# A change to a kernel

A Trainium2 kernel in raw Bass. Each change is traced through the code before it is run; then its result is given, and at the end why.

## The inputs

From the reference program:

~~~python
D_MODEL = 1024
BATCH = 1
SEQ = 1024
DEPTH = 1
N_MIXERS = 2
POOL_EXPAND = 2
D_POOL = POOL_EXPAND * D_MODEL
POOL_WINDOWS = (2, 4, 8, 16)
N_POOL_GROUPS = len(POOL_WINDOWS)
POOL_GROUP = D_POOL // N_POOL_GROUPS
HEAD_DIM = 64
N_HEADS = D_MODEL // HEAD_DIM
N_KV = 4
HPG = N_HEADS // N_KV
D_ATT = N_HEADS * HEAD_DIM
D_KV = N_KV * HEAD_DIM
N_BRANCH = 3
CMP_BLOCK = 32
CMP_STRIDE = 16
CMP_HIDDEN = 4 * HEAD_DIM
SEL_BLOCK = 64
SEL_TOPN = 8
WINDOW = 256
Q_BLOCK = 64
NSA_SPLITS = (D_ATT, D_KV, D_KV, D_KV, D_KV, D_KV, D_KV, D_ATT, N_BRANCH * N_HEADS)
NSA_VALUE_SLOTS = (2, 4, 6)
D_NSA_IN = sum(NSA_SPLITS)
N_POOL_LAYERS = (DEPTH + N_MIXERS - 1) // N_MIXERS
N_NSA_LAYERS = DEPTH // N_MIXERS
DN_ALPHA = (2.0 * DEPTH) ** 0.25
DN_BETA = (8.0 * DEPTH) ** -0.25
LN_EPS = 1e-5
NEG_INF = -1e30
FORCE_SCORE = 1e9
DEPTH_2 = 2
GRID_W = 64
CTX_LEN = 256
N_HEADS_2 = D_MODEL // HEAD_DIM
A_KV_HEADS = 4
A_GROUPS = N_HEADS_2 // A_KV_HEADS
A_WINDOW = 128
A_BLOCK = 128
def setup_inputs(seed=0):
    out = dict(first_inputs(seed))
    for name, value in second_inputs(seed + 1).items():
        if name != "x":
            out[name + "_2"] = value
    return out
def setup_inputs(seed=0):
    import zlib
    import numpy as np
    out = dict(_drawn_inputs(seed))
    spreads = {}
    factors = {'ln_b': 2.734,
     'pool_scale': 79.561,
     'b_ada_2': 8.0,
     'a_sink_2': 44.691,
     'b_rel_bias_2': 4.474,
     'ctx_2': 2.864}
    for name, (base, spread) in spreads.items():
        noise = np.random.default_rng([zlib.crc32(name.encode()), seed]).standard_normal(out[name].shape)
        drawn = base * np.exp(spread * noise) if base else spread * noise
        out[name] = __import__('jax').numpy.asarray(drawn.astype(out[name].dtype))
    for name, factor in factors.items():
        out[name] = (out[name] * factor).astype(out[name].dtype)
    return out
~~~

## The kernel

This version passes the check below. Parts that the changes do not touch are left out, as marked.

~~~python
from collections import namedtuple
from contextlib import ExitStack
import numpy as np
import concourse.bass as bass
from concourse import mybir
F32 = mybir.dt.float32
F32R = mybir.dt.float32r
ALU = mybir.AluOpType
ACT = mybir.ActivationFunctionType
P = 128
D = 1024
S = 1024
C = 256
TC = S + C
KT = D // P
HALF = 512
UNIT = KT * P
HD = 64
HEADS = 16
PAIRS = HEADS // 2
Q_SCALE = HD ** -0.5
LN_EPS = 1e-5
ALPHA_1 = 2.0 ** 0.25
ALPHA_2 = 4.0 ** 0.25
MASKED = -1e30
NO_MAX = 3e38
SLOTS = 4
GROUPS = 4
WINDOWS = (2, 4, 8, 16)
PAD = 16
W_SLOTS = 3
L1_UNITS = 14
L1_CHUNKS = 8 * 2 + 2 * 4 + 4 * 4
ADA_UNITS = 48
OUT_AGAIN = ((0, 1, 3, 4, 5, 6, 7), (3, 4, 5, 6, 7))
OUT_UNITS = tuple(KT + len(again) for again in OUT_AGAIN)
L1_LAST = (GROUPS - 1) * L1_UNITS
A_UNIT = GROUPS * L1_UNITS + 4
AO_UNIT = A_UNIT + 20
B_UNIT = AO_UNIT + OUT_UNITS[0]
BO_UNIT = B_UNIT + 4 * PAIRS
ALL_UNITS = BO_UNIT + OUT_UNITS[1]
UNIT_SRC = list(range(GROUPS * L1_UNITS)) + list(range(L1_LAST + 10, L1_LAST + 14))
UNIT_SRC += range(GROUPS * L1_UNITS, GROUPS * L1_UNITS + 20 + KT)
A_OUT = UNIT_SRC[-1] + 1 - KT
UNIT_SRC += [A_OUT + o for o in OUT_AGAIN[0]] + list(range(A_OUT + KT, A_OUT + KT + 4 * PAIRS + KT))
UNIT_SRC += [A_OUT + KT + 4 * PAIRS + o for o in OUT_AGAIN[1]]
assert len(UNIT_SRC) == ALL_UNITS
LAT_CHUNKS = [(0, HALF), (HALF, HALF)]
ALL_CHUNKS = LAT_CHUNKS + [(S, C)]
MOD_ORDER = ((2, 0, 1), (0, 2, 1))
MODS = tuple([(ch, k) for ch in order for k in range(KT)] for order in MOD_ORDER)
# ... lines 53 to 58 stand in the diff
ROWS = S // GRID
BAND = P // ROWS
LAT_KEYS = 3 * P
KEYS = LAT_KEYS + C
KEY_TILES = KEYS // P
TAB = 2 * ROWS - 1
TAB_RUN = (ROWS - 1) * TAB + ROWS + BAND
BIAS_FIRST = (0, -1, -1)
MASK_AT = (0, 2 * P, 5 * P)
B_BUILDS = 3
LAST_BIAS_USE = (0, 6, 7)
CTX_TILE = S // P
TILES = (CTX_TILE + 1, S // P)
TILE0 = (0, PAIRS * TILES[0])
STEP0 = tuple(2 * t for t in TILE0)
B_STEPS = 2 * TILES[1]
V_TILE, V_TURNS, V_TILES = (0, 3), (2, 2), (S // P + C // P, S // P + C // P)
STAGED = PAIRS - 2
A_PLAN = [[("k", 0), ("q", 0), ("v", 0), ("g", 0), ("t", 0)], [("q", 1), ("g", 1)], [("q", 2), ("k", 1), ("g", 2)],
          [("q", 3), ("v", 1), ("g", 3)]] + [[("q", j), ("g", j)] for j in range(4, PAIRS)]
B_PLAN = [[(kind, 0) for kind in "qkvgt"]] + [[(kind, j) for kind in "vqkg"] for j in range(1, PAIRS)]
PLANS = (A_PLAN, B_PLAN)
ROPES = [part for stage in A_PLAN for part in stage if part[0] in "qk"]
A_START = [("k", 2), ("q", 2), ("k", 0), ("v", 2), ("q", 0), ("v", 0), ("k", 1), ("q", 1), ("v", 1)]
A_START += [("g", 0), ("t", 0), ("t", 1), ("g", 1), ("g", 2), ("t", 2)]
B_START = [("q", 0), ("k", 0), ("v", 0), ("k", 2), ("v", 2), ("q", 1), ("k", 1), ("v", 1), ("g", 0)]
B_START += [("t", 0), ("t", 1), ("g", 1), ("t", 2)]
STARTS = (A_START, B_START)
Chunk = namedtuple("Chunk", "index kind pair n unit t0 tn k0 steps")
def lay_out(layer, unit, index):
    turns = [(0, 4), (4, 4), (8, 2)]
    stages = []
    for stage in PLANS[layer]:
        row = []
        for kind, pair in stage:
            if kind == "t":
                row += [Chunk(0, kind, pair, n, None, t0, tn, 0, tn) for n, (t0, tn) in enumerate(turns)]
            else:
# ... lines 97 to 137 left out
CHUNKS = tuple({part: sorted((c for c in row if (c.kind, c.pair) == part), key=lambda c: c.n)
                for row, stage in zip(rows, plan) for part in stage} for rows, plan in zip(STAGES, PLANS))
# ... lines 140 to 186 left out
Y_FIRST = (((0, HALF), (S, C)), ((0, HALF),))
# ... lines 188 to 201 left out
class Chain:
    def __init__(self, eng, sem):
        self.eng, self.sem, self.base = eng, sem, 0
    def __call__(self, ins):
        ins.then_inc(self.sem, 1)
        self.base += 1
        self.eng.wait_ge(self.sem, self.base)
def build(nc, a):
    ctx = ExitStack()
    sems = {}
    def sem(name):
        sems[name] = ctx.enter_context(nc.semaphore(name))
        return sems[name]
# ... lines 215 to 238 left out
    stats = sb("stats", [P, ROW_SLOTS, 12])
    mean_var = sb("mean_var", [P, ROW_SLOTS, 2])
    neg_mean = sb("neg_mean", [P, ROW_SLOTS])
    rstd = sb("rstd", [P, ROW_SLOTS])
    var_eps = sb("var_eps", [P, ROW_SLOTS])
    minus_half = sb("minus_half", [P, 1])
    neg_max = sb("neg_max", [P, SLOTS, 2])
    row_sum = sb("row_sum", [P, SLOTS, 2])
# ... lines 247 to 263 left out
    c_in = sb("c_in", [P, 2, D], offset=g_at + 3 * 4 * (PAD + S))
# ... lines 265 to 273 left out
    u_tmp = sb("u_tmp", [P, MOD_SLOTS, HALF], offset=after_u)
    x_hat = sb("x_hat", [P, 2, D], offset=after_u + 8192)
    res = sb("res", [P, 2, TC], offset=after_u + 16384)
    out_tile = sb("out_tile", [P, OUT_SLOTS, D], offset=after_u + 49152)
    g_row = sb("g_row", [P, D], offset=after_u + 40960)
    b_row = sb("b_row", [P, D], offset=after_u + 45056)
# ... lines 280 to 317 left out
    bias = sb("bias", [P, 2, B_BUILDS, KEYS])
    tab = [sb(f"tab{h}", [P, ROWS, TAB], offset=ada_at + 4 * h * ROWS * TAB) for h in range(2)]
    b_mask = sb("b_mask", [P, 7 * P])
    psum = ctx.enter_context(nc.psum_tensor("psum", [P, 8 * HALF], F32))
    def bank(n, count=1):
        return psum[:, n * HALF:(n + count) * HALF]
    pj = [bank(6), bank(7)]
    ps_first = [bank(4), bank(5)]
    ps_score = [bank(0, 2), bank(2, 2)]
    ps_pt = [bank(4), bank(5)]
    ps_rows = [bank(2 * n, 2) for n in range(ROW_SLOTS)]
    ps_back = bank(4, 2)
    c_silu = [bank(2 * who, 2) for who in range(2)]
    ada_products = bank(4, 2)
    residual = [nc.dram_tensor(f"residual{n}", [KT, P, TC if n == 0 else S], F32, kind="Internal").ap()
                for n in range(2)]
    staged = [nc.dram_tensor(f"staged{n}", [STAGED, P, TC if n == 0 else S], F32, kind="Internal").ap()
              for n in range(2)]
    w_loaded = [sem(f"w_loaded{n}") for n in range(W_SLOTS)]
    w_hi_done, w_split = sem("w_hi_done"), sem("w_split")
    ada_loaded, ada_done = sem("ada_loaded"), sem("ada_done")
    last_done = sem("last_done")
    pj_done, pj_free = sem("pj_done"), [sem("pj_free0"), sem("pj_free1")]
    const_loaded, ctx_loaded = sem("const_loaded"), sem("ctx_loaded")
    x_loaded = [sem(f"x_loaded{k}") for k in range(KT)]
    u_first = sem("u_first")
    x_hi_done, x_split, x_scaled, c_ready = sem("x_hi_done"), sem("x_split"), sem("x_scaled"), sem("c_ready")
    u_used, m_split, g_hi_done, g_split = sem("u_used"), sem("m_split"), sem("g_hi_done"), sem("g_split")
    ln_var, ln_rstd = sem("ln_var"), sem("ln_rstd")
    ln_turned, ln_scaled, ln_norm, ln_back, ln_stored = sem("ln_turned"), sem("ln_scaled"), sem("ln_norm"), sem("ln_back"), sem("ln_stored")
    par_ready = sem("par_ready")
    t_done, t_free = sem("t_done"), sem("t_free")
    mod_done, mod_split = sem("mod_done"), sem("mod_split")
    res_ready, res_stored = sem("res_ready"), sem("res_stored")
    res_loaded = [sem("res_loaded0"), sem("res_loaded1")]
    early_loaded = sem("early_loaded")
    rope_loaded, mask_loaded, rows_loaded = sem("rope_loaded"), sem("mask_loaded"), sem("rows_loaded")
    rope_turned, rope_scaled = sem("rope_turned"), sem("rope_scaled")
    rope_added, rows_hi = sem("rope_added"), sem("rows_hi")
    q_split, k_split, b_hi_done = sem("q_split"), sem("k_split"), sem("b_hi_done")
    tab_loaded, bias_ready = sem("tab_loaded"), sem("bias_ready")
    score_done, logit_done, prob_done = sem("score_done"), sem("logit_done"), sem("prob_done")
    rec_done, prob_scaled = sem("rec_done"), sem("prob_scaled")
    pt_done, pt_act, pt_dve = sem("pt_done"), sem("pt_act"), sem("pt_dve")
    pv_done, gate_tanh, gated = sem("pv_done"), sem("gate_tanh"), sem("gated")
    y_stored, y_loaded = sem("y_stored"), [sem(f"y_loaded{k}") for k in range(STAGED)]
# ... lines 364 to 369 stand in the diff
    block = ctx.enter_context(nc.Block())
    def start_at_one(eng, ready, value, signals):
        for s in signals:
            eng.wait_ge(ready, value).then_inc(s, 1)
    def after(eng, signal, count):
        return eng.wait_ge(signal, count + 1)
    def consumed(eng, c):
        after(eng, pj_free[c.index % 2], c.index // 2 + 1)
    def one(ap):
        return ap.rearrange("a p n -> (a p) n")
    def col(t, n, lo=None, hi=None):
        lo, hi = lo or 0, hi or t.shape[2]
        return t[:, bass.ds(n, 1), lo:hi].rearrange("p a n -> p (a n)")
    def from_halves(ap):
        return ap.rearrange("p (h k n) -> p k h n", h=2, n=HD)
    def by_halves(ap):
        return ap.rearrange("p (k h n) -> p k h n", h=2, n=HD)
    def half_features(ap, h):
        return ap.rearrange("p (k m) -> p k m", m=P)[:, :, h * HD:(h + 1) * HD]
    def key_span(t):
        ctx = (KEYS - C, S, C)
        if t == CTX_TILE:
            return P, [(P, S, C), ctx], [8, 9, 8, 9], 3 * P
        if t == 0:
            return P, [(P, 0, 2 * P), ctx], [0, 1, 8, 9], P
        if t == S // P - 1:
            return P, [(P, (t - 1) * P, 2 * P), ctx], [t - 1, t, 8, 9], 5 * P
        return 0, [(0, (t - 1) * P, 3 * P), ctx], [t - 1, t, t + 1, 8, 9], 0
    def in_bands(rows, n):
        return rows[:, 0:S].rearrange("p (b r c) -> p r b c", c=BAND, r=ROWS)[:, n * ROWS // 2:(n + 1) * ROWS // 2]
    def by_rows(ap):
        return ap.rearrange("p (r b c) -> p r b c", b=S // P, c=BAND)
    def half_columns(rows, n):
        return rows[:, 0:S].rearrange("p (r c) -> p r c", c=GRID)[:, :, n * GRID // 2:(n + 1) * GRID // 2]
    def first_key(layer, t):
        return key_span(t)[0]
    def turned_values(layer, pair, t, h):
        n, turns = 2 * (t - V_TILE[layer]) + h, V_TURNS[layer]
        there = (pair < PAIRS - 1 if layer == 1 else pair == 3) and 0 <= n < V_TILES[layer] // turns
        return slice(n * turns, (n + 1) * turns) if there else None
    def out_bank(layer, g):
        aside = 0 <= g - (TILE0[layer] + (PAIRS - 1) * TILES[layer] - 1) < 3
        wide = 2 * P if layer == 0 and (g - TILE0[0]) % TILES[0] == CTX_TILE else P
        return (pj[EARLY[layer][0].index % 2][:, 0:wide], True) if aside else (bank(3)[:, HALF - wide:HALF], False)
# ... lines 414 to 435 left out
    def _(sp):
# ... lines 437 to 493 left out
        def store_out(i):
            sp.wait_ge(out_ready, i + 1)
            sp.dma_start(a["out"][i], out_tile[:, i % OUT_SLOTS, :]).then_inc(out_stored[i % OUT_SLOTS], 16)
        def store_last():
            i = S // P - 2
            sp.wait_ge(last_ready, 1)
            sp.dma_start(a["out"][i], out_tile[:, i % OUT_SLOTS, :]).then_inc(out_stored[i % OUT_SLOTS], 16)
            i += 1
            for h in range(2):
                half = slice(h * HALF, (h + 1) * HALF)
                sp.wait_ge(last_ready, h + 2)
                sp.dma_start(a["out"][i, :, half], out_tile[:, i % OUT_SLOTS, half]).then_inc(out_stored[i % OUT_SLOTS], 16)
        def load_out(layer):
# ... lines 507 to 509 left out
            if layer == 1:
                sp.wait_ge(gated, TILE0[1] + PAIRS * TILES[1])
                for dst, src in ((g_row, "ln_g3"), (b_row, "ln_b3")):
                    sp.dma_start(dst[:, :], bass.AP(tensor=a[src].tensor, offset=0, ap=[[0, P], [1, D]])).then_inc(rows_loaded, 16)
# ... lines 514 to 569 left out
        for s in range(OUT_SLOTS):
            sp.wait_ge(out_stored[s], 16 * (S // P // OUT_SLOTS + (s == OUT_SLOTS - 1)))
# ... lines 572 to 574 left out
    def _(pool):
# ... lines 576 to 583 left out
        def residuals(layer, ch):
            t0, tn = ALL_CHUNKS[ch]
            for k in range(KT):
                pool.wait_ge(mod_done, mod_count(layer, ch) - KT + k + 1)
                x = act_buf[:, k, t0:t0 + tn]
                if ch == 2:
                    ins = pool.tensor_scalar(x, x, ALPHA_2, None, ALU.mult)
                else:
                    ins = pool.tensor_scalar(x, x, par[:, 4 + 6 * layer, k:k + 1], par[:, 5 + 6 * layer, k:k + 1],
                                             ALU.mult, ALU.add)
                ins.then_inc(res_ready, 1)
        def root(ln, i):
            n = LN0[ln] + i
            s = slice(n % ROW_SLOTS, n % ROW_SLOTS + 1)
            pool.wait_ge(ln_var, n + 1)
            if ln == 2 and i >= ROW_SLOTS:
                pool.wait_ge(out_scaled, i - ROW_SLOTS + 1)
            elif n >= ROW_SLOTS:
                pool.wait_ge(ln_norm, n - ROW_SLOTS + 1)
            pool.tensor_tensor(rstd[:, s], var_eps[:, s], minus_half[:, :], ALU.pow).then_inc(ln_rstd, 1)
# ... lines 604 to 619 left out
        def rope(kind, pair):
            n, raw = ROPES.index((kind, pair)), a_raw[kind, pair]
            pool.wait_ge(rope_turned, n + 1)
            pool.tensor_tensor(a_swap[:, :], a_swap[:, :], rope_sin[:, :], ALU.mult).then_inc(rope_scaled, 1)
            if pair:
                pool.tensor_tensor(raw[:, 0:S], raw[:, 0:S], rope_cos[:, :], ALU.mult).then_inc(rope_scaled, 1)
        def split_y(layer, *pairs):
            for k in pairs:
# ... lines 628 to 633 left out
                for t0, tn in Y_FIRST[layer]:
                    ins = pool.tensor_copy(u_hi[:, k, t0:t0 + tn], src[:, t0:t0 + tn])
                ins.then_inc(y_hi_done, 1)
        def split_late(layer, *pairs):
            for k in pairs:
# ... lines 639 to 642 left out
                src = y_all[:, k, HALF:S] if k < STAGED else y_buf[layer][k % 2][:, HALF:S]
                pool.tensor_copy(u_hi[:, k, HALF:S], src).then_inc(y_late_hi, 1)
                pool.wait_ge(y_late_hi, (KT - 1) * layer + k + 1)
                pool.tensor_tensor(u_lo[:, k, HALF:S], src, u_hi[:, k, HALF:S].bitcast(F32), ALU.subtract).then_inc(y_late, 1)
# ... lines 647 to 657 left out
        for k in POOL_LOW[0]:
            pool.wait_ge(y_hi_done, k + 1)
            for t0, tn in Y_FIRST[0]:
                ins = pool.tensor_tensor(u_lo[:, k, t0:t0 + tn], y_all[:, k, t0:t0 + tn], u_hi[:, k, t0:t0 + tn].bitcast(F32),
                                         ALU.subtract)
            ins.then_inc(y_split_pool, 1)
# ... lines 664 to 666 left out
        pool.memset(bias[:, :, :, LAT_KEYS:KEYS], 0.0).then_inc(pool_step, 1)
# ... lines 668 to 679 left out
        def bias_tile(j, b):
            lo = 0 if b == 1 else P
            for h in range(2):
                if j:
                    pool.wait_ge(logit_done, STEP0[1] + (j - 1) * B_STEPS + 2 * LAST_BIAS_USE[b] + h + 1)
                dst = bias[:, h, b, lo:LAT_KEYS].rearrange("p (g r c) -> p g r c", r=ROWS, c=BAND)
                mask = b_mask[:, MASK_AT[b]:MASK_AT[b] + LAT_KEYS - lo].rearrange("p (g r c) -> p g r c", r=ROWS, c=BAND)
                for g in range((LAT_KEYS - lo) // P):
                    at = (1 - BIAS_FIRST[b] - g) * BAND
                    ins = pool.tensor_tensor(dst[:, g], tab[h][:, :, at:at + BAND][:, ::-1, ::-1], mask[:, g], ALU.add)
                ins.then_inc(bias_ready, 1)
        def first_bias(j):
            pool.wait_ge(tab_loaded, (j + 1) * 32)
            for h in range(2):
                flat = tab[h].rearrange("p r c -> p (r c)")[:, 0:TAB_RUN]
                step(pool.tensor_scalar(flat, flat, 1.0 / Q_SCALE, None, ALU.mult))
# ... lines 696 to 719 left out
        def finish_row(t):
            pool.wait_ge(out_scaled, t + 1)
            out = out_tile[:, t % OUT_SLOTS, :]
            pool.tensor_tensor(out, out, b_row[:, :], ALU.add).then_inc(out_ready, 1)
# ... lines 724 to 736 left out
    def _(pe):
# ... lines 738 to 742 left out
        def turn_tiles(out, source):
            for k in range(KT):
                for half in range(2):
                    r, c = slice(half * HD, (half + 1) * HD), half * HALF + k * HD
                    tr = pe.transpose(out[:, c:c + HD], source[k][r, :], ident[r, r])
            return tr
        def to_rows(ln, i):
            n, t = LN0[ln] + i, LN_TILES[ln][i]
            if n >= ROW_SLOTS:
                pe.wait_ge(ln_norm, n - ROW_SLOTS + 1)
            turn_tiles(ps_rows[n % ROW_SLOTS], [act_buf[:, k, t * P:(t + 1) * P] for k in range(KT)]).then_inc(ln_turned, 1)
        def to_columns(ln, i):
            n = LN0[ln] + i
            pe.wait_ge(ln_norm, n + 1)
            if n:
                pe.wait_ge(ln_stored, n)
            turn_tiles(ps_back, [x_hat[:, n % 2, k * P:(k + 1) * P] for k in range(KT)]).then_inc(ln_back, 1)
        def dense(c, unit, w0, xs, kts, h, low=None):
            slot, out, t = unit % W_SLOTS, pj[c % 2], slice(h * HALF, (h + 1) * HALF)
# ... lines 762 to 769 left out
        def as_loaded():
            order = [(n, k) for k0 in (0, 3) for n in range(2) for k in range(k0, k0 + 3)] + [(n, k) for k in (6, 7) for n in range(2)]
            for n, k in order:
# ... lines 773 to 775 left out
                for h in range(2):
                    t = slice(h * HALF, (h + 1) * HALF)
# ... lines 778 to 812 left out
        def work(layer, part):
            for c, lo, hi in part:
                out = pj[c.index % 2] if c.kind != "t" else ps_pt[c.n % 2]
                if c.kind == "t":
                    pe.wait_ge(ln_stored, LN0[layer + 1])
# ... lines 818 to 823 left out
                if c.kind == "t":
                    rows = a_raw["v", c.pair] if layer == 0 else b_vt
# ... lines 826 to 828 left out
                    for t in range(c.t0 + lo, c.t0 + hi):
                        mm = pe.transpose(out[:, (t - c.t0) * P:(t - c.t0 + 1) * P], rows[:, t * P:(t + 1) * P], ident[:, :])
# ... lines 831 to 843 left out
        def scores(layer, g):
# ... lines 845 to 854 left out
            for i, (c, k0, n) in enumerate(key_span(t)[1]):
                at, q0 = score_column(layer, t, c), (t + i if ctx_queries(layer, t) else t) * P
                for m, (q, k) in enumerate(((qh, kh), (qh, kl), (ql, kh))):
                    for h in range(2):
                        r = slice(h * HD, (h + 1) * HD)
                        if m == 0 and h == 1 and at + n > HALF and g >= 3 and not out_bank(layer, g - 3)[1]:
# ... lines 861 to 865 left out
        def turn_probs(layer, g, h):
# ... lines 867 to 874 left out
            for c in range(key_tiles(layer, t)):
                k0 = first_key(layer, t) + c * P - (1 if ctx_queries(layer, t) and c < 2 else 0)
                for n in range(2):
                    r = slice(n * HD, (n + 1) * HD)
                    tr = pe.transpose(ps_pt[n][:, c * HD:(c + 1) * HD], logits[s % SLOTS][r, k0:k0 + P], ident[r, r])
            tiles = turned_values(layer, pair, t, h)
            if tiles is not None:
                rows = b_vt if layer == 1 else a_raw["v", 1]
                for v in CHUNKS[layer]["v", pair + 1 if layer == 1 else 1]:
                    consumed(pe, v)
                for c, tile in enumerate(range(tiles.start, tiles.stop)):
                    for n in range(2):
                        r = slice(n * HD, (n + 1) * HD)
                        at = (key_tiles(layer, t) + c) * HD
                        tr = pe.transpose(ps_pt[n][:, at:at + HD], rows[r, tile * P:(tile + 1) * P], ident[r, r])
            tr.then_inc(pt_done, 1)
        def outputs(layer, g):
# ... lines 892 to 902 left out
            for c, tile in enumerate(tiles):
# ... lines 904 to 906 left out
                for h in range(2):
                    r = slice(h * HD, (h + 1) * HD)
# ... lines 909 to 998 left out
        def last_pair_there(layer, c):
            if c.t0 == HALF:
# ... lines 1001 to 1048 left out
    def _(act):
# ... lines 1050 to 1055 left out
        act.activation(var_eps[:, 0:1], minus_half[:, :], ACT.Copy)
# ... lines 1057 to 1060 left out
        for k in range(KT):
            act.wait_ge(x_loaded[k], 16)
            act.activation(x_hi[:, k, :], act_buf[:, k, 0:S], ACT.Copy).then_inc(x_hi_done, 1)
        act.dma_start(c_in[:, :, :], bass.AP(tensor=a["c_rows"].tensor, offset=0, ap=[[0, P], [D, 2], [1, D]])).then_inc(const_loaded, 16)
# ... lines 1065 to 1067 left out
        for g in range(GROUPS):
            for i in range(4):
# ... lines 1070 to 1073 left out
                for h in range(2):
                    wait_chunk(l1_chunk(g, "u", i, h))
                    src, signal = (ps_first[h], u_first) if g == 0 and i == 1 else (pj[h], pj_free[h])
                    act.activation(u_pad[i % 2][:, PAD + h * HALF:PAD + (h + 1) * HALF], src, ACT.Copy).then_inc(signal, 1)
                for k in range(2 * i, 2 * i + 2) if g == 0 else ():
                    act.wait_ge(x_split, k + 1)
                    act.activation(act_buf[:, k, 0:S], act_buf[:, k, 0:S], ACT.Copy, scale=ALPHA_1).then_inc(x_scaled, 1)
# ... lines 1081 to 1085 left out
            for n in range(8):
                i, h = n // 2, n % 2
                after(act, pj_free[h], l1_chunk(g, "m", i, h) // 2 + 1)
                act.activation(g_hi[:, i, h * HALF:(h + 1) * HALF].rearrange("p (a b) -> p a b", b=C),
                               gate_tile(i)[:, 2 * h:2 * h + 2, :], ACT.Copy).then_inc(g_hi_done, 1)
        def modulate(layer, ch, *ks):
            t0, tn = ALL_CHUNKS[ch]
            q = 6 * layer + (2 if ch == 2 else 0)
            for k in ks:
# ... lines 1095 to 1099 left out
                act.activation(u_tmp[:, n % MOD_SLOTS, 0:tn], x, ACT.Identity, scale=f, bias=o)
                act.activation(u_hi[:, k, t0:t0 + tn], x, ACT.Identity, scale=f, bias=o).then_inc(mod_done, 1)
        def store_columns(ln, i, settle=False):
            n, t = LN0[ln] + i, LN_TILES[ln][i]
            act.wait_ge(ln_back, n + 1)
            act.activation(act_buf[:, :, t * P:(t + 1) * P].rearrange("p k (h n) -> p k h n", n=HD), from_halves(ps_back),
                           ACT.Copy).then_inc(ln_stored, 1)
            if settle:
                act.wait_ge(ln_stored, n + 1)
        def normalise(n, scaled):
            s = n % ROW_SLOTS
# ... lines 1111 to 1113 left out
            act.activation(by_halves(x_hat[:, n % 2, :]), from_halves(ps_rows[s]), ACT.Identity, scale=rstd[:, s:s + 1],
                           bias=neg_mean[:, s:s + 1]).then_inc(ln_norm, 1)
        def take(layer, c):
# ... lines 1117 to 1120 left out
            if c.kind == "g":
# ... lines 1122 to 1130 left out
                act.activation(out, src, ACT.Tanh, scale=0.5).then_inc(gate_tanh, 1)
            elif layer == 0:
# ... lines 1133 to 1137 left out
                act.activation(raw[:, span], src, ACT.Copy, scale=Q_SCALE if c.kind == "q" else 1.0).then_inc(
                    pj_free[c.index % 2], 1)
            elif c.kind == "q":
                act.activation(in_bands(bq[c.pair % 2][0], c.n), by_rows(src), ACT.Copy).then_inc(b_hi_done, 1)
            elif c.kind == "k":
                hi = bk[c.pair % 2][0]
                if c.n < 2:
                    ins = act.activation(in_bands(hi, c.n), by_rows(src), ACT.Copy)
                else:
                    ins = act.activation(hi[:, span], src, ACT.Copy)
                ins.then_inc(b_hi_done, 1)
            else:
# ... lines 1150 to 1153 left out
                if c.n < 2:
                    ins = act.activation(in_bands(b_vt, c.n), by_rows(src), ACT.Copy)
                else:
                    ins = act.activation(b_vt[:, span], src, ACT.Copy)
                ins.then_inc(pj_free[c.index % 2], 1)
        def probs(layer, g, h):
# ... lines 1160 to 1163 left out
            if ctx_queries(layer, t):
                row = lg[:, c0 - 1:c0 + C]
                act.activation(row, row, ACT.Exp, scale=-1.0, bias=neg_max[:, n, 1:2], accum_out=row_sum[:, n, 1:2])
                c0 += C
            act.activation(lg[:, c0:end], lg[:, c0 + 1:end + 1], ACT.Exp, scale=-1.0,
                           bias=neg_max[:, n, 0:1], accum_out=row_sum[:, n, 0:1]).then_inc(prob_done, 1)
        def divide(layer, g, h):
# ... lines 1171 to 1174 left out
            if ctx_queries(layer, t):
                pr = logits[n][:, c0 - 1:c0 + C - 1]
                act.activation(pr, pr, ACT.Copy, scale=row_rec[:, n, 1:2])
                c0 += C
            pr = logits[n][:, c0:KEYS]
            act.activation(pr, pr, ACT.Copy, scale=row_rec[:, n, 0:1]).then_inc(prob_scaled, 1)
        def take_probs(layer, g, h):
# ... lines 1182 to 1187 left out
            if tiles is not None:
                v = bv[(pair + 1) % 2] if layer == 1 else av[1]
                act.activation(v[:, tiles, 0:HD], ps_pt[0][:, n * HD:(n + V_TURNS[layer]) * HD].rearrange(
                    "p (t d) -> p t d", d=HD), ACT.Copy)
            act.activation(prob_t[:, g % 2, h, 0:n, 0:HD], ps_pt[0][:, 0:n * HD].rearrange("p (t q) -> p t q", q=HD),
                           ACT.Copy).then_inc(pt_act, 1)
# ... lines 1194 to 1198 left out
        def high_rows(kind):
            act.wait_ge(rope_added, "kq".index(kind) + 1)
            act.activation((aq if kind == "q" else ak)[0][0][:, :], a_raw[kind, 0][:, :], ACT.Copy).then_inc(rows_hi, 1)
# ... lines 1202 to 1247 left out
            for g in range(first, end):
                pair, t, _ = steps_of(layer, g)
                more = g + 1 < end
                if g > first:
                    take_probs(layer, g - 1, 1)
                take_probs(layer, g, 0)
                if more:
                    probs(layer, g + 1, 0)
                    probs(layer, g + 1, 1)
                    divide(layer, g + 1, 0)
                for c in ended(PARTS[layer][pair][t]):
                    take(layer, c)
                if more:
                    divide(layer, g + 1, 1)
            take_probs(layer, end - 1, 1)
        def split_last(layer):
            act.wait_ge(gated, TILE0[layer] + PAIRS * TILES[layer])
            for t0, tn in y_spans(layer):
                act.activation(u_hi[:, KT - 1, t0:t0 + tn], y_buf[layer][(KT - 1) % 2][:, t0:t0 + tn], ACT.Copy).then_inc(y_hi_done, 1)
        act.wait_ge(par_ready, 2)
        act.wait_ge(ctx_loaded, 16)
        act.wait_ge(pj_done, l1_chunk(GROUPS - 1, "m", 3, 1) + 1)
        modulate(0, 2, *range(KT))
        for i in range(4):
            normalise(i, i + 1)
            if i:
                store_columns(0, i - 1)
        store_columns(0, 3, settle=True)
        modulate(0, 0, *range(4))
        start_a()
        attention(0)
        split_last(0)
        for i in range(4):
            store_columns(1, i, settle=i == 3)
        modulate(1, 0, *range(4))
        store_columns(1, 4)
        modulate(1, 0, *range(4, KT))
        store_columns(1, 5, settle=True)
        modulate(1, 2, *range(KT))
# ... lines 1287 to 1298 stand in the diff
        def wait_chunk(c):
            dve.wait_ge(pj_done, c + 1)
        start_at_one(dve, x_loaded[0], 16, (ada_done, u_used))
        for k in range(KT):
            dve.wait_ge(x_hi_done, k + 1)
            dve.tensor_tensor(x_lo[:, k, :], act_buf[:, k, 0:S], x_hi[:, k, :].bitcast(F32), ALU.subtract).then_inc(x_split, 1)
        dve.wait_ge(const_loaded, 16 * 5)
        step(dve.tensor_scalar(sink_neg[:, :], sink_neg[:, :], -1.0, None, ALU.mult))
        def window(g, i):
            w = WINDOWS[g]
            for h in range(2):
                if g == 0 and i == 1:
                    dve.wait_ge(u_first, 2)
                else:
                    after(dve, pj_free[h], l1_chunk(g, "u", i, h) // 2 + (2 if g == 0 and i == 0 else 1))
            u = u_pad[i % 2]
            src, lo, sh = u, 0, 1
            for n in range(g + 1):
                dst = win[n % 2]
                lo += sh
                step(dve.tensor_tensor(dst[:, lo:PAD + S], src[:, lo:PAD + S], src[:, lo - sh:PAD + S - sh], ALU.add))
                src, sh = dst, 2 * sh
            step(dve.tensor_tensor(src[:, PAD:2 * PAD], src[:, PAD:2 * PAD], corr[:, g, :], ALU.mult))
            m = win[(g + 1) % 2]
            dve.scalar_tensor_tensor(m[:, PAD:], src[:, PAD:], 1.0 / w, u[:, PAD:], ALU.mult,
                                     ALU.subtract).then_inc(u_used, 1)
            after(dve, u_used, 4 * g + i + 1)
            step(dve.tensor_copy(m_hi[:, i, :], m[:, PAD:]))
            dve.tensor_tensor(m_lo[:, i, :], m[:, PAD:], m_hi[:, i, :].bitcast(F32), ALU.subtract).then_inc(m_split, 1)
            dve.wait_ge(m_split, 4 * g + i + 1)
        def modulation(n):
            dve.wait_ge(ada_loaded, 16 * (n + 1))
            dve.wait_ge(c_ready, 2)
            for who in range(2):
                ins = dve.tensor_tensor_reduce(ada_products, w_ada[:, :], c_silu[who], 1.0, b_ada[:, n:n + 1], ALU.mult, ALU.add,
                                               ada[:, n, who:who + 1])
                if who == 0:
                    step(ins)
            ins.then_inc(ada_done, 1)
            after(dve, ada_done, n + 1)
        def factors():
            after(dve, ada_done, ADA_UNITS)
            for layer, g, b in ((0, ln_g1, ln_b1), (1, ln_g2, ln_b2)):
                n, q = 24 * layer, 6 * layer
                for who in range(2):
                    shift, scale = ada[:, n:n + KT, who], ada[:, n + KT:n + 2 * KT, who]
                    f, o = par[:, q + 2 * who, :], par[:, q + 2 * who + 1, :]
                    if layer == 0 and who == 1:
                        step(dve.tensor_scalar(f, scale, 1.0, None, ALU.add))
                        step(dve.tensor_copy(o, shift))
                        continue
                    step(dve.tensor_scalar(f, scale, 1.0, None, ALU.add))
                    step(dve.tensor_tensor(o, f, b, ALU.mult))
                    step(dve.tensor_tensor(o, o, shift, ALU.add))
                    step(dve.tensor_tensor(f, f, g, ALU.mult))
                step(dve.tensor_scalar(par[:, q + 4, :], g, ALPHA_2, None, ALU.mult))
                dve.tensor_scalar(par[:, q + 5, :], b, ALPHA_2, None, ALU.mult).then_inc(par_ready, 1)
        def gated_low(g, n):
            i, h = n // 2, n % 2
            dve.wait_ge(g_hi_done, 8 * g + n + 1)
            dve.tensor_tensor(g_lo[:, i, h * HALF:(h + 1) * HALF].rearrange("p (a b) -> p a b", b=C),
                              gate_tile(i)[:, 2 * h:2 * h + 2, :],
                              g_hi[:, i, h * HALF:(h + 1) * HALF].bitcast(F32).rearrange("p (a b) -> p a b", b=C),
                              ALU.subtract).then_inc(g_split, 1)
        def add_y(g, o, h):
            wait_chunk(l1_chunk(g, "y", o, h))
            y, l = act_buf[:, o, h * HALF:(h + 1) * HALF], l1_chunk(g, "y", o, h) % 2
            dve.tensor_tensor(y, pj[l], y, ALU.add).then_inc(pj_free[l], 1)
        for g in range(GROUPS):
# ... lines 1368 to 1380 left out
            for n in range(8):
# ... lines 1382 to 1384 left out
                dve.scalar_tensor_tensor(gt, pj[h].rearrange("p (a b) -> p a b", b=C), pool_scale[:, 4 * g + i:4 * g + i + 1],
                                         gt, ALU.mult, ALU.mult).then_inc(pj_free[h], 1)
# ... lines 1387 to 1400 left out
        def statistics(n):
            s, rows = n % ROW_SLOTS, ps_rows[n % ROW_SLOTS]
            dve.wait_ge(ln_turned, n + 1)
            dve.bn_stats(stats[:, s, 0:6], rows[:, 0:HALF])
            step(dve.bn_stats(stats[:, s, 6:12], rows[:, HALF:D]))
            step(dve.bn_aggr(mean_var[:, s, :], stats[:, s, :]))
            dve.tensor_scalar(var_eps[:, s:s + 1], mean_var[:, s, 1:2], LN_EPS, None, ALU.add).then_inc(ln_var, 1)
        def scales(n):
            s = n % ROW_SLOTS
            dve.wait_ge(ln_rstd, n + 1)
            dve.tensor_scalar(neg_mean[:, s:s + 1], mean_var[:, s, 0:1], rstd[:, s:s + 1], -1.0, ALU.mult,
                              ALU.mult).then_inc(ln_scaled, 1)
        def normalise(ln, i):
            n = LN0[ln] + i
            s = n % ROW_SLOTS
            statistics(n)
            dve.wait_ge(ln_rstd, n + 1)
            if n >= 2:
                dve.wait_ge(ln_back, n - 1)
            dve.tensor_scalar(by_halves(x_hat[:, n % 2, :]), from_halves(ps_rows[s]), mean_var[:, s, 0:1], rstd[:, s:s + 1], ALU.subtract,
                              ALU.mult).then_inc(ln_norm, 1)
        def low_part(layer, ch, *ks):
            t0, tn = ALL_CHUNKS[ch]
            for k in ks:
                n = mod_count(layer, ch) - KT + k
                dve.wait_ge(mod_done, n + 1)
                dve.tensor_tensor(u_lo[:, k, t0:t0 + tn], u_tmp[:, n % MOD_SLOTS, 0:tn], u_hi[:, k, t0:t0 + tn].bitcast(F32),
                                  ALU.subtract).then_inc(mod_split, 1)
        def centre_last(i):
            n = LN0[2] + i
            s = n % ROW_SLOTS
            if i >= 2:
                dve.wait_ge(ln_rstd, n - 1)
            statistics(n)
            if i == 0:
                dve.wait_ge(rows_loaded, 16 * 2)
            if i >= OUT_SLOTS:
                dve.wait_ge(out_stored[i % OUT_SLOTS], 16)
            for h in range(2):
                rows = ps_rows[s][:, h * HALF:(h + 1) * HALF].rearrange("p (k n) -> p k n", n=HD)
# ... lines 1441 to 1446 stand in the diff
            dve.wait_ge(ln_norm, n + 1)
            dve.wait_ge(ln_rstd, n + 1)
            for part in parts:
                out = out_tile[:, i % OUT_SLOTS, part]
                dve.scalar_tensor_tensor(out, out, rstd[:, s:s + 1], b_row[:, part], ALU.mult, ALU.add).then_inc(last_ready, 1)
        swap = [(n + 16) % 32 for n in range(32)]
        def turn_rope(kind, pair):
            raw = a_raw[kind, pair]
            for c in CHUNKS[0][kind, pair][0:2]:
                consumed(dve, c)
            dve.stream_shuffle(a_swap[:, :], raw[:, 0:S], swap).then_inc(rope_turned, 1)
        def by_cosine(kind, pair):
            raw = a_raw[kind, pair]
            dve.wait_ge(rope_loaded, 16 * 2)
            step(dve.tensor_tensor(raw[:, 0:S], raw[:, 0:S], rope_cos[:, :], ALU.mult))
        def add_rope(kind, pair):
            raw = a_raw[kind, pair]
            dve.wait_ge(rope_scaled, rope_count(ROPES.index((kind, pair))))
            ins = dve.tensor_tensor(raw[:, 0:S], raw[:, 0:S], a_swap[:, :], ALU.add)
            if (kind, pair) in ROPES[:2]:
                ins.then_inc(rope_added, 1)
                dve.wait_ge(rope_added, ROPES.index((kind, pair)) + 1)
            else:
                step(ins)
        def low_rows(kind):
            raw, (hi, lo) = a_raw[kind, 0], (aq if kind == "q" else ak)[0]
            dve.wait_ge(rows_hi, "kq".index(kind) + 1)
            dve.tensor_tensor(lo[:, :], raw[:, :], hi[:, :].bitcast(F32), ALU.subtract).then_inc(
                q_split if kind == "q" else k_split, 1)
        def split_rows(kind, pair):
            raw = a_raw[kind, pair]
            hi, lo = aq[pair % 2] if kind == "q" else ak[pair]
            consumed(dve, CHUNKS[0][kind, pair][2])
            step(dve.tensor_copy(hi[:, :], raw[:, :]))
            dve.tensor_tensor(lo[:, :], raw[:, :], hi[:, :].bitcast(F32), ALU.subtract).then_inc(
                q_split if kind == "q" else k_split, 1)
        def rope_due(pair, n):
            for part, (turn, add, split) in rope_times(pair).items():
                if n == turn:
                    turn_rope(*part)
                if n == add:
# ... lines 1488 to 1490 left out
        def take(layer, c):
# ... lines 1492 to 1499 left out
            elif c.kind == "g":
# ... lines 1501 to 1506 left out
                dve.scalar_tensor_tensor(y, y, 1.0, src, ALU.add, ALU.mult).then_inc(free, 1)
# ... lines 1508 to 1515 left out
        def logit(layer, g, h):
# ... lines 1517 to 1521 left out
            if layer == 0:
# ... lines 1523 to 1525 left out
                if t == CTX_TILE:
# ... lines 1527 to 1529 left out
                    dve.tensor_tensor_reduce(logits[n][:, c0 - 1:mid - 1], ps_score[h][:, score_column(0, t, c0):score_column(0, t, mid)],
                                             a_mask[:, m0:m0 + C], -1.0, start, ALU.add, ALU.min, neg_max[:, n, 1:2])
                    c0 = mid
                add = a_mask[:, m0:m0 + KEYS - c0]
            else:
                b = 0 if t == 0 else 2 if t == TILES[1] - 1 else 1
                start, add = NO_MAX, bias[:, h, b, c0:KEYS]
                dve.wait_ge(bias_ready, pair * (2 * B_BUILDS) + (2 * b + h + 1))
            dve.wait_ge(score_done, s + 1)
            dve.tensor_tensor_reduce(logits[n][:, c0 + 1:KEYS + 1], ps_score[h][:, score_column(layer, t, c0):score_column(layer, t, KEYS)], add,
                                     (-1.0, -Q_SCALE)[layer], start, ALU.add, ALU.min, neg_max[:, n, 0:1]).then_inc(logit_done, 1)
        def invert(layer, g, h):
# ... lines 1542 to 1544 left out
            dve.reciprocal(row_rec[:, n, 0:groups], row_sum[:, n, 0:groups]).then_inc(rec_done, 1)
        def take_probs(layer, g, h):
# ... lines 1547 to 1552 left out
            if tiles is not None:
                v = bv[(pair + 1) % 2] if layer == 1 else av[1]
                dve.tensor_copy(v[:, tiles, HD:P], ps_pt[1][:, n * HD:(n + V_TURNS[layer]) * HD].rearrange(
                    "p (t d) -> p t d", d=HD))
            dve.tensor_copy(prob_t[:, g % 2, h, 0:n, HD:P], ps_pt[1][:, 0:n * HD].rearrange("p (t q) -> p t q", q=HD)).then_inc(pt_dve, 1)
        def gate_output(layer, g):
# ... lines 1559 to 1564 left out
            dve.scalar_tensor_tensor(y, out, 0.5, y, ALU.mult, ALU.mult).then_inc(gated, 1)
        def low_y(layer, k, n=0):
            dve.wait_ge(y_hi_done, (KT - 1 + len(ALL_CHUNKS)) * layer + k + n + 1)
            src = y_all[:, k, :] if k < STAGED else y_buf[layer][k % 2]
            for t0, tn in Y_FIRST[layer] if k < KT - 1 else y_spans(layer)[n:n + 1]:
                ins = dve.tensor_tensor(u_lo[:, k, t0:t0 + tn], src[:, t0:t0 + tn], u_hi[:, k, t0:t0 + tn].bitcast(F32), ALU.subtract)
            ins.then_inc(y_split, 1)
# ... lines 1572 to 1642 left out
        def residual_sum(layer, c):
            o, span = c.pair, slice(c.t0, c.t0 + c.tn)
            add = out = early[layer][:, o % 2, span]
# ... lines 1646 to 1649 left out
            if c.kind == "o":
                place, count = RES_PLACE[c.index]
                dve.wait_ge(res_loaded[place], count)
                add = res[:, place, span]
            g = ada[:, 24 * layer + 16 + o, c.n // 2:c.n // 2 + 1]
            if c.kind == "r":
                dve.wait_ge(last_done, c.index + 1)
                dve.scalar_tensor_tensor(out, bank(c.index % 4)[:, 0:c.tn], g, add, ALU.mult, ALU.add)
                return
            dve.wait_ge(pj_done, c.index + 1)
            dve.scalar_tensor_tensor(out, pj[c.index % 2][:, 0:c.tn], g, add, ALU.mult, ALU.add).then_inc(pj_free[c.index % 2], 1)
        def output_sums(layer):
            dve.wait_ge(y_split, sum(LOW_COUNT[:layer + 1]))
            n = len(EARLY[layer])
            third = OUTS[layer][n:n + (2, 1)[layer]]
            for c in LAST[layer][:2] + third + LAST[layer][2:]:
                residual_sum(layer, c)
            for c in OUTS[layer][n + len(third):-len(AGAIN[layer])]:
                residual_sum(layer, c)
            for i, c in enumerate(AGAIN[layer]):
                if layer == 0 and i:
                    normalise(1, i - 1)
                if layer == 1 and i:
                    centre_last(i - 1)
                if layer == 0 and i == 5:
                    low_part(1, 0, 0, 1)
                residual_sum(layer, c)
                if layer == 0 and i >= 5:
                    low_part(1, 0, *((2, 3), (4, 5, 6, 7))[i - 5])
        g = GROUPS - 1
        for o in range(KT):
            add_y(g, o, 0)
            if o >= 4:
                low_part(0, 2, *range((0, 1, 3, 5, 8)[o - 4], (0, 1, 3, 5, 8)[o - 3]))
        for o in range(KT):
            add_y(g, o, 1)
            if o <= 3:
                statistics(o)
                scales(o)
            if o == 6:
                low_part(0, 0, 0)
        start_a()
        attention(0)
        output_sums(0)
# ... lines 1694 to 1702 stand in the diff
    return w[:, cols].reshape(KT, P, P).transpose(1, 0, 2).reshape(P, UNIT)
def four_tiles(w, ot):
    return w[:, ot * P:(ot + 2) * P].reshape(4, P, 2, P).transpose(1, 2, 0, 3).reshape(P, UNIT)
def weight_units(w_in, w_grp, w_out, a_in, a_out, b_in, b_out):
    units, span = [], np.arange(P)
    width = GROUPS * HALF
    for g in range(GROUPS):
        units += [columns_of(w_in, g * HALF + i * P + span) for i in range(4)]
        units += [columns_of(w_in, width + g * HALF + i * P + span) for i in range(4)]
        units += [four_tiles(w_grp[g], ot) for ot in (0, 2)]
        units += [four_tiles(w_out[g * HALF:(g + 1) * HALF], ot) for ot in (0, 2, 4, 6)]
    pairs = np.concatenate([pair_heads(jj) for jj in range(PAIRS)])
    for kind, n in (part for stage in A_PLAN for part in stage):
        if kind == "q":
            units.append(columns_of(a_in, pair_heads(n)))
        elif kind == "g":
            units.append(columns_of(a_in, D + 4 * P + pair_heads(n)))
        elif kind != "t":
            units.append(columns_of(a_in, D + (2 * P if kind == "v" else 0) + n * P + span))
    units += [columns_of(a_out[pairs], ot * P + span) for ot in range(KT)]
    for kind, j in (part for stage in B_PLAN for part in stage):
        if kind != "t":
            units.append(columns_of(b_in, "qkvg".index(kind) * D + j * P + span))
    units += [columns_of(b_out, ot * P + span) for ot in range(KT)]
    assert len(units) == max(UNIT_SRC) + 1
    return np.stack(units)
def pair_heads(jj):
    m, i = jj // 4, jj % 4
    return np.concatenate([(8 * m + 4 * h + i) * HD + np.arange(HD) for h in range(2)])
def turned(x):
    return x.T.reshape(KT, P, -1).transpose(1, 0, 2)
def by_feature(v):
    return v.reshape(-1, P).T
def shape_tables():
    t = {"ident": np.eye(P)}
    n = np.arange(PAD)
    t["corr"] = np.broadcast_to(np.stack([w / np.minimum(n + 1, w) for w in WINDOWS]), (P, GROUPS, PAD))
    p = np.arange(P)
    rr, qq = (n[:, None, None, None] for n in (p // BAND, p % BAND))
# ... lines 1742 to 1751 left out
    before, behind = (np.where(seen, 0, MASKED) for seen in (col[None] >= p[:, None], col[None] <= p[:, None]))
# ... lines 1753 to 1763 left out
def kernel(**inputs):
# ... lines 1765 to 1770 left out
    arrays["w_ada"] = x["w_ada_2"].transpose(0, 2, 1).reshape(ADA_UNITS, P, D)
# ... lines 1772 to 1784 left out
    aps["out"] = nc.dram_tensor("out", (S // P, P, D), F32, kind="ExternalOutput").ap()
    build(nc, aps)
    r = run_bass_kernel_spmd(nc, [{n + "_in": v for n, v in arrays.items()}], core_ids=[0])
    return r.results[0]["out"].reshape(1, S, D)
~~~

## The check

Each version is built for the chip and then run in the instruction-level simulator with its race detector on. The run must end, and the outputs must be finite and agree with the reference within bounds. A version can fail by a data race, a semaphore race, a deadlock, NaN or inf, wrong values, a read of memory that it has not written, or a refusal by the build. The simulator fills memory that was never written with NaN and refuses most reads of bytes that still belong to an earlier tile.

## Change 1, to the kernel above

~~~diff
--- before.py
+++ after.py
@@ -53,6 +53,7 @@
 MOD_SLOTS = 4
 ROW_SLOTS = 2
 OUT_SLOTS = 4
+SUMMED = (5, 7)
 LN_TILES = (list(range(8)), [0, 1, 2, 3, 8, 9, 4, 5, 6, 7], list(range(8)))
 LN0 = (0, 8, 18)
 GRID = 64
@@ -364,6 +365,7 @@
     late_part = sem("late_part")
     y_more, y_late_hi, y_late = [sem(f"y_more{k}") for k in range(STAGED)], sem("y_late_hi"), sem("y_late")
     y_hi_done, y_split, y_split_pool = sem("y_hi_done"), sem("y_split"), sem("y_split_pool")
+    sum_done, mean_done, square_done = sem("sum_done"), sem("mean_done"), sem("square_done")
     out_scaled, out_ready, last_ready = sem("out_scaled"), sem("out_ready"), sem("last_ready")
     out_stored = [sem(f"out_stored{s}") for s in range(OUT_SLOTS)]
     dve_step, pool_step = sem("dve_step"), sem("pool_step")
@@ -1287,12 +1289,28 @@
         start_b()
         attention(1)
         split_last(1)
-        for i in range(S // P - 2):
+        def scale_row(i):
             n = LN0[2] + i
             act.wait_ge(ln_norm, n + 1)
             act.wait_ge(ln_rstd, n + 1)
             out = out_tile[:, i % OUT_SLOTS, :]
             act.activation(out, out, ACT.Copy, scale=rstd[:, n % ROW_SLOTS:n % ROW_SLOTS + 1]).then_inc(out_scaled, 1)
+        def sums_of(j):
+            n = LN0[2] + SUMMED[j]
+            s = n % ROW_SLOTS
+            act.wait_ge(ln_turned, n + 1)
+            act.activation(x_hat[:, s, :], ps_rows[s][:, :], ACT.Copy, accum_out=row_sum[:, s, 0:1]).then_inc(sum_done, 1)
+            act.wait_ge(sum_done, j + 1)
+            act.activation(neg_mean[:, s:s + 1], row_sum[:, s, 0:1], ACT.Copy, scale=-1.0 / D).then_inc(mean_done, 1)
+            act.wait_ge(mean_done, j + 1)
+            act.activation(x_hat[:, s, :], ps_rows[s][:, :], ACT.Square, bias=neg_mean[:, s:s + 1],
+                           accum_out=row_sum[:, s, 1:2]).then_inc(square_done, 1)
+        for i in range(4):
+            scale_row(i)
+        sums_of(0)
+        scale_row(4)
+        sums_of(1)
+        scale_row(5)
     @block.vector
     def _(dve):
         step = Chain(dve, dve_step)
@@ -1441,6 +1459,19 @@
                 ins = dve.scalar_tensor_tensor(half_features(out_tile[:, i % OUT_SLOTS, :], h), rows, mean_var[:, s, 0:1],
                                                half_features(g_row[:, :], h), ALU.subtract, ALU.mult)
             ins.then_inc(ln_norm, 1)
+        def centre_summed(j):
+            i = SUMMED[j]
+            n = LN0[2] + i
+            s = n % ROW_SLOTS
+            dve.wait_ge(square_done, j + 1)
+            dve.wait_ge(out_stored[i % OUT_SLOTS], 16)
+            for h in range(2):
+                rows = ps_rows[s][:, h * HALF:(h + 1) * HALF].rearrange("p (k n) -> p k n", n=HD)
+                ins = dve.scalar_tensor_tensor(half_features(out_tile[:, i % OUT_SLOTS, :], h), rows, neg_mean[:, s:s + 1],
+                                               half_features(g_row[:, :], h), ALU.add, ALU.mult)
+            ins.then_inc(ln_norm, 1)
+            dve.wait_ge(ln_rstd, n - 1)
+            dve.tensor_scalar(var_eps[:, s:s + 1], row_sum[:, s, 1:2], 1.0 / D, LN_EPS, ALU.mult, ALU.add).then_inc(ln_var, 1)
         def finish_last(i, *parts):
             n = LN0[2] + i
             s = n % ROW_SLOTS
@@ -1694,9 +1725,11 @@
         start_b()
         attention(1)
         output_sums(1)
-        for i in range(4, S // P):
-            centre_last(i)
+        centre_last(4)
+        centre_summed(0)
+        centre_last(6)
         finish_last(S // P - 2, slice(0, D))
+        centre_summed(1)
         finish_last(S // P - 1, slice(0, HALF), slice(HALF, D))
     ctx.close()
 def columns_of(w, cols):
~~~

### Trace

1. Hunks in order.
   - Constant `SUMMED = (5, 7)`: the two output rows that change method.
   - Three new semaphores: `sum_done`, `mean_done`, `square_done`.
   - ACT tail: `scale_row(0..3)`, `sums_of(0)`, `scale_row(4)`, `sums_of(1)`, `scale_row(5)`. It touches `x_hat`, `row_sum`, `neg_mean`, `ps_rows`.
   - DVE gains `centre_summed(j)`, which reads `neg_mean`, `row_sum`, `ps_rows`, `g_row` and writes `out_tile`, `var_eps`.
   - DVE tail: `centre_last(4)`, `centre_summed(0)`, `centre_last(6)`, `finish_last(6)`, `centre_summed(1)`, `finish_last(7)`.

2. Slots. `LN0[2]` is 18, so rows 5 and 7 are n = 23 and 25. With `ROW_SLOTS = 2` both give s = 1. Both summed rows therefore share `x_hat[:, 1, :]`, `neg_mean[:, 1:2]`, `row_sum[:, 1, 0:1]`, `row_sum[:, 1, 1:2]` and `ps_rows[1]` (banks 2 and 3). Row 6 uses s = 0.

3. Arithmetic. The copy's accumulator gives the sum over 1024 columns. `scale=-1.0 / D` turns it into minus the mean. `Square` with `bias=neg_mean` accumulates the squared deviations, and DVE computes `row_sum * (1.0 / D) + LN_EPS`. The old path subtracted the mean and the new one adds minus the mean. The half-wise column order of `ps_rows` does not change a sum, and `half_features` still places the columns. Values agree with the old method.

4. Operand rules. The Trainium skill's ScalarE page gives ACTIVATE a scale, a per-partition bias and an accumulator output, and ScalarE may read PSUM. A `[P, 1024]` PSUM read over two banks already occurs in `from_halves(ps_rows[s])`. DVE's new `scalar_tensor_tensor` has one PSUM tensor and one SBUF tensor, as `centre_last` has.

5. Same-engine reads on ACT. Does the scale by -1/D see the finished accumulator? `act.wait_ge(sum_done, j + 1)` stands between. Does `Square` see the finished bias? `act.wait_ge(mean_done, j + 1)` stands between. The two writes of `x_hat[:, 1, :]` in one call are separated by the same waits.

6. Deadlock, row 5. `sums_of(0)` waits `ln_turned` 24. PE's `to_rows(2, 5)` waits `ln_norm` n - 1 = 22, met by row 3, which `output_sums(1)` centres (i = 4 of AGAIN). So `square_done` reaches 1 without needing row 4. `centre_summed(0)` then waits `out_stored[1]` 16 (row 1) and `ln_rstd` 22 (row 3's root); neither needs row 5.

7. Deadlock, later rows. `scale_row(4)` waits `ln_norm` 23 and `ln_rstd` 23; the root for row 4 needs `out_scaled` 3. `sums_of(1)` waits `ln_turned` 26, and PE's `to_rows(2, 7)` waits `ln_norm` 24, from `centre_summed(0)`. `scale_row(5)` waits `ln_rstd` 24, whose root needs `out_scaled` 4. `centre_last(6)` needs `ln_rstd` 23 and `out_stored[2]`. `finish_last(6)` needs `ln_rstd` 25, whose root needs `out_scaled` 5, given by `scale_row(4)`. The root for row 7 needs `out_scaled` 6, given by `scale_row(5)`, which does not need row 7's root. No cycle appears; the Pool tail's loop order is left out.

8. Counter values. `ln_norm` rises on DVE in row order 4, 5, 6, 7 to 23, 24, 25, 26; `ln_var` likewise, since each summed row raises it before the next row's `statistics`. `last_ready` still rises once for row 6 and twice for row 7. Each new semaphore has a single producer, ACT.

9. PSUM banks. Could DVE and ACT read banks 2 and 3 together? DVE's access to row 5 waits `square_done` 1, after ACT's last read. PE's overwrite for row 7 waits `ln_norm` 24, after DVE's read. Row 6 sits in banks 0 and 1. `var_eps[:, 1:2]` is guarded by `ln_rstd` n - 1, which is 22 or 24, the root of the previous tenant of that slot.

10. First use of the borrowed buffers. `row_sum` and `neg_mean` were used in attention and the first normalisation. The attention readers lie before `output_sums(1)` on DVE, and `ln_turned` 24 follows `ln_norm` 22, which follows those. `x_hat` lies at `after_u + 8192` to `after_u + 16384`, clear of `res`. Further tensors that may share those bytes are on left-out lines.

11. Second use, `neg_mean[:, 1:2]`. `sums_of(1)` overwrites what DVE reads for row 5. DVE's reader is the `scalar_tensor_tensor` whose second half carries `.then_inc(ln_norm, 1)`; that gives 24, PE waits for it, and PE's `ln_turned` 26 releases ACT. Both halves are on one FIFO engine and the last one signals. This path holds, and it covers `x_hat` and `ps_rows[1]` also.

12. Second use, `row_sum[:, 1, 1:2]`. DVE reads it in `dve.tensor_scalar(var_eps[:, s:s + 1], row_sum[:, s, 1:2], ...)`, and that line comes after `ins.then_inc(ln_norm, 1)` and after `dve.wait_ge(ln_rstd, n - 1)`. Its completion raises `ln_var` to 24. `sums_of(1)` writes the same column through `accum_out=row_sum[:, s, 1:2]`. Is there a path from that read to that write?

13. ACT's waits before the second `Square`: `scale_row(4)` has `ln_norm` 23 and `ln_rstd` 23, both for row 4. `ln_turned` 26 reaches back through PE to `ln_norm` 24, the increment before the read. `sum_done` and `mean_done` are ACT's own. The wait that would cover the read, `ln_rstd` 24 (Pool's root after `ln_var` 24), is in `scale_row(5)`, which follows `sums_of(1)`. So no wait orders DVE's row-5 variance read against ACT's row-7 write of the same four bytes per partition.

14. Does anything else order it? The PE function `to_rows` waits only for `ln_norm`, and its source `act_buf` was finished by the residual sums. The Trainium skill's overview says the engines run in parallel and synchronise only through semaphores. Time normally favours the read, since ACT must first await sixteen transposes and run a copy over 1024 columns, but distance in time is not an order. The detector has two unordered accesses, one a write.

15. `row_sum[:, 1, 0:1]` is read only by ACT, behind `mean_done`, so it stays clean.

16. Weighing: arithmetic, operands, progress, banks and the other shared buffers hold on the printed lines. The reuse of `row_sum[:, 1, 1:2]` between rows 5 and 7 is unordered on every schedule, because `ln_norm` is signalled one instruction too early to cover the variance read. Forecast: the race detector reports a data race between DVE's read in `centre_summed(0)` and ACT's accumulator write in `sums_of(1)`. The remaining doubt is a wait on PE's left-out tail.

Verdict before the run: it fails with a data race (chance of passing: 14 in 100).

### Result

The version failed with a data race.

~~~text
RaceCondition: Single-core race (core 0)
WRITE(row_sum_65) without proper synchronization with prior op READ(row_sum_65) which is DVE instruction #2168, but this WRITE is only synchronized with DVE instructions through #2167.
Prior Instruction I-25161 : DVE TensorScalarPtr wait:S[ln_rstd]>=22 out=[dt.float32@var_eps_62_set+1:[[2, 128], [1, 1]]] in=[dt.float32@row_sum_65_set+3:[[8, 128], [1, 1]], 0.0009765625, 0.00001] op0=AluOpType.mult reverse0=False op1=AluOpType.add reverse1=False apply_transpose=False is_tensor_scalar_addr=False is_scalar_tensor_tensor=False is_tensor_tensor_scan=False negate_second_output=False  update:S[ln_var]++1
Current Instruction I-20651 : ACT Activation wait:S[mean_done]>=2 out=[dt.float32@x_hat_84_set+1024:[[2048, 128], [1, 1024]], dt.float32@row_sum_65_set+3:[[8, 128], [1, 1]]] in=[dt.float32@psum_set+1024:[[4096, 128], [1, 1024]], dt.float32@neg_mean_60_set+1:[[2, 128], [1, 1]], 1, 0] func=ActivationFunctionType.Square  update:S[square_done]++1
~~~

## Trying a fix

Steps 12 and 13 found this: the READ at `ln_rstd`>=22 is `centre_summed(0)`'s variance line, the WRITE at `mean_done`>=2 is `sums_of(1)`'s Square; `row_sum` +3 is slot 1, column 1. ACT needs `ln_var` 24, which is n - 1, raised by the read itself.

~~~diff
--- before.py
+++ after.py
@@ -1300,4 +1300,5 @@
             s = n % ROW_SLOTS
             act.wait_ge(ln_turned, n + 1)
+            act.wait_ge(ln_var, n - 1)
             act.activation(x_hat[:, s, :], ps_rows[s][:, :], ACT.Copy, accum_out=row_sum[:, s, 0:1]).then_inc(sum_done, 1)
             act.wait_ge(sum_done, j + 1)
~~~

`ln_var` 24 is reached only when row 5's variance read completes, so row 7's accumulator write follows it. For row 5 the wait asks for 22, already raised by row 3. Row 5's read needs `square_done` 1, `out_stored[1]` and `ln_rstd` 22, none of which needs `sums_of(1)`, so no cycle arises. All `ln_var` increments come from DVE in order. The remaining risk is a hidden fault or numerical difference after the stopped instruction. Chance of passing: 90 in 100.

The patched version passed the check.

The pass confirms that a wait for `ln_var` 24 orders the two accesses without deadlock in the simulator; the patched version was not run on a chip. The patch cures the fault. It gives up the overlap of row 7's first copy and mean with row 5's variance line, although only the `Square` writes the contested column. A wait directly before that `Square` would also serve. For row 5 the wait adds no order.

## Why change 1 failed

The rule, from the message and the Trainium skill's overview, is that engines are ordered only by semaphores, so a wait covers a read only if its path starts at that read's completion or later. Before the change the variance of these rows came from `mean_var`, which DVE both wrote and read behind its own step waits, and the tail left `row_sum` alone.

On a chip the overwrite could give row 5 row 7's variance, since no wait forbids it. The read's own wait is already met, because `scale_row(3)` waits for the same `ln_rstd` 22 before `sums_of(0)`, and ACT must still await 16 transposes and two activations. Harm is therefore unlikely in time but not excluded; not run.

The trace in hindsight. Steps 12 and 13 decided it. The counts 22, 23, 24, 25 and 26 recompute from n = 18 + i.

Step 15 is false as worded: "read only by ACT". `invert` has DVE read `row_sum[:, n, 0:groups]` in attention; only the tail's reads of that column are ACT's, after `sum_done`.

Step 14's "finished by the residual sums" rests partly on left-out lines. Steps 7 and 16 admit left-out Pool and PE tails; the message settles that no unseen wait covers the read. The patched version's pass settles step 7's deadlock doubt in the simulator, with the added wait in place.

To carry over. When a scratch column is reused by another engine, check that the semaphore path to the new write starts at or after the last read of that column, not at an earlier increment by the same reader, as `ln_norm` was here.
